# Transposes of the residual into PSUM banks 4 to 7 at two points of the second block's layer loop: order and waits

A Trainium2 kernel in raw Bass, reviewed for correctness before it was run.

## The reference

~~~python
import jax, jax.numpy as jnp
from jax import lax
import numpy as np
D_MODEL = 1024
BATCH = 1
SEQ = 256
DEPTH = 1
POOL_WIDTH = D_MODEL // 2
POOL_WINDOWS = (2, 4, 8, 16)
N_POOL_GROUPS = len(POOL_WINDOWS)
POOL_GROUP = POOL_WIDTH // N_POOL_GROUPS
N_HEADS = 8
HEAD_DIM = 64
ATTN_WIDTH = N_HEADS * HEAD_DIM
MOBA_BLOCK = 256
MOBA_TOPK = 3
Q_CHUNK = 32
D_FF = 4 * D_MODEL
N_BRANCHES = 2
IN_WIDTH = POOL_WIDTH + 3 * ATTN_WIDTH + N_BRANCHES * D_MODEL
EPS = 1e-6
NEG = -1e30
def rmsnorm(x, g):
    xf = x.astype(jnp.float32)
    y = xf * lax.rsqrt(jnp.mean(xf * xf, axis=-1, keepdims=True) + EPS) * g.astype(jnp.float32)
    return y.astype(x.dtype)
def alibi_slopes(n_heads):
    return jnp.asarray(2.0 ** (-8.0 * np.arange(1, n_heads + 1) / n_heads), dtype=jnp.float32)
def pool_mixer(p, pool_w, pool_scale):
    pf = p.astype(jnp.float32)
    B, S, _ = pf.shape
    cs = jnp.concatenate([jnp.zeros_like(pf[:, :1]), jnp.cumsum(pf, axis=1)], axis=1)
    t = jnp.arange(S)
    outs = []
    for g, w in enumerate(POOL_WINDOWS):
        sl = slice(g * POOL_GROUP, (g + 1) * POOL_GROUP)
        lo = jnp.maximum(t + 1 - w, 0)
        win_sum = cs[:, 1:, sl] - cs[:, lo, sl]
        count = jnp.minimum(t + 1, w).astype(jnp.float32)[None, :, None]
        outs.append(win_sum / count - pf[:, :, sl])
    y = jnp.stack(outs, axis=2)
    y = jnp.einsum('bsgc,gcd->bsgd', y, pool_w.astype(jnp.float32))
    y = y.reshape(B, S, POOL_WIDTH) * pool_scale.astype(jnp.float32)
    return y.astype(p.dtype)
def moba_attention(q, k, v):
    B, S, H, Dh = q.shape
    nb = -(-S // MOBA_BLOCK)
    s_pad = nb * MOBA_BLOCK
    qf = q.transpose(0, 2, 1, 3).astype(jnp.float32) * (HEAD_DIM ** -0.5)
    pad = ((0, 0), (0, 0), (0, s_pad - S), (0, 0))
    kf = jnp.pad(k.transpose(0, 2, 1, 3).astype(jnp.float32), pad)
    vf = jnp.pad(v.transpose(0, 2, 1, 3).astype(jnp.float32), pad)
    kb = kf.reshape(B, H, nb, MOBA_BLOCK, Dh)
    vb = vf.reshape(B, H, nb, MOBA_BLOCK, Dh)
    slope = alibi_slopes(H)[None, :, None, None]
    t = jnp.arange(S)
    qblk = t // MOBA_BLOCK
    k_sel = min(MOBA_TOPK, nb - 1)
    if k_sel > 0:
        kmean = jnp.mean(kb, axis=3)
        gate = jnp.einsum('bhsd,bhnd->bhsn', qf, kmean)
        past = jnp.arange(nb)[None, :] < qblk[:, None]
        gate = jnp.where(past[None, None], gate, NEG)
        _, sel = lax.top_k(gate, k_sel)
    else:
        sel = jnp.zeros((B, H, S, 0), dtype=jnp.int32)
    n_chunks = S // Q_CHUNK
    q_c = qf.reshape(B, H, n_chunks, Q_CHUNK, Dh).transpose(2, 0, 1, 3, 4)
    sel_c = sel.reshape(B, H, n_chunks, Q_CHUNK, k_sel).transpose(2, 0, 1, 3, 4)
    bi = jnp.arange(B)[:, None, None]
    hi = jnp.arange(H)[None, :, None]
    kpos_in = jnp.arange(MOBA_BLOCK)
    def chunk_attn(args):
        c, qc, selc = args
        tq = c * Q_CHUNK + jnp.arange(Q_CHUNK)
        own = (c * Q_CHUNK) // MOBA_BLOCK
        k_own = lax.dynamic_slice_in_dim(kf, own * MOBA_BLOCK, MOBA_BLOCK, axis=2)
        v_own = lax.dynamic_slice_in_dim(vf, own * MOBA_BLOCK, MOBA_BLOCK, axis=2)
        ks = own * MOBA_BLOCK + kpos_in
        dist = (tq[:, None] - ks[None, :]).astype(jnp.float32)
        s_own = jnp.einsum('bhqd,bhkd->bhqk', qc, k_own) - slope * dist[None, None]
        s_own = jnp.where((ks[None, :] <= tq[:, None])[None, None], s_own, NEG)
        scores = [s_own]
        idxs = []
        for j in range(k_sel):
            idx = selc[..., j]
            kg = kb[bi, hi, idx]
            kpos = idx[..., None] * MOBA_BLOCK + kpos_in
            d = (tq[None, None, :, None] - kpos).astype(jnp.float32)
            s = jnp.einsum('bhqd,bhqkd->bhqk', qc, kg) - slope * d
            s = jnp.where((idx < own)[..., None], s, NEG)
            scores.append(s)
            idxs.append(idx)
        p = jax.nn.softmax(jnp.concatenate(scores, axis=-1), axis=-1)
        out = jnp.einsum('bhqk,bhkd->bhqd', p[..., :MOBA_BLOCK], v_own)
        for j, idx in enumerate(idxs):
            vg = vb[bi, hi, idx]
            pj = p[..., (j + 1) * MOBA_BLOCK:(j + 2) * MOBA_BLOCK]
            out = out + jnp.einsum('bhqk,bhqkd->bhqd', pj, vg)
        return out
    out = lax.map(chunk_attn, (jnp.arange(n_chunks), q_c, sel_c))
    out = out.transpose(1, 0, 3, 2, 4).reshape(B, S, H * Dh)
    return out.astype(q.dtype)
def first_inputs(seed: int = 0) -> dict:
    key = jax.random.key(seed)
    ks = jax.random.split(key, 16)
    f32 = jnp.float32
    def nrm(k, shape, fan_in):
        return jax.random.normal(k, shape, f32) * (fan_in ** -0.5)
    def gain(k, shape):
        return 1.0 + 0.02 * jax.random.normal(k, shape, f32)
    L = DEPTH
    return {
        "x": jax.random.normal(ks[0], (BATCH, SEQ, D_MODEL), f32),
        "norm_mix_pre": gain(ks[1], (L, D_MODEL)),
        "w_in": nrm(ks[2], (L, D_MODEL, IN_WIDTH), D_MODEL),
        "b_gate": 0.01 * jax.random.normal(ks[3], (L, N_BRANCHES * D_MODEL), f32),
        "pool_w": nrm(ks[4], (L, N_POOL_GROUPS, POOL_GROUP, POOL_GROUP), POOL_GROUP),
        "pool_scale": gain(ks[5], (L, POOL_WIDTH)),
        "w_branch_pool": nrm(ks[6], (L, POOL_WIDTH, D_MODEL), POOL_WIDTH),
        "w_branch_attn": nrm(ks[7], (L, ATTN_WIDTH, D_MODEL), ATTN_WIDTH),
        "w_out": nrm(ks[8], (L, D_MODEL, D_MODEL), D_MODEL),
        "norm_mix_post": gain(ks[9], (L, D_MODEL)),
        "norm_mlp_pre": gain(ks[10], (L, D_MODEL)),
        "w_up": nrm(ks[11], (L, D_MODEL, D_FF), D_MODEL),
        "w_down": nrm(ks[12], (L, D_FF, D_MODEL), D_FF),
        "norm_mlp_post": gain(ks[13], (L, D_MODEL)),
    }
def first_block(x, norm_mix_pre, w_in, b_gate, pool_w, pool_scale, w_branch_pool, w_branch_attn, w_out,
              norm_mix_post, norm_mlp_pre, w_up, w_down, norm_mlp_post):
    B, S, _ = x.shape
    h = x
    o_q = POOL_WIDTH
    o_k = o_q + ATTN_WIDTH
    o_v = o_k + ATTN_WIDTH
    o_g = o_v + ATTN_WIDTH
    for l in range(DEPTH):
        u = rmsnorm(h, norm_mix_pre[l])
        z = u @ w_in[l]
        p = z[..., :o_q]
        q = z[..., o_q:o_k].reshape(B, S, N_HEADS, HEAD_DIM)
        k = z[..., o_k:o_v].reshape(B, S, N_HEADS, HEAD_DIM)
        v = z[..., o_v:o_g].reshape(B, S, N_HEADS, HEAD_DIM)
        g = z[..., o_g:] + b_gate[l]
        g_pool, g_attn = g[..., :D_MODEL], g[..., D_MODEL:]
        y_pool = pool_mixer(p, pool_w[l], pool_scale[l]) @ w_branch_pool[l]
        y_attn = moba_attention(q, k, v) @ w_branch_attn[l]
        m = jax.nn.sigmoid(g_pool) * y_pool + jax.nn.sigmoid(g_attn) * y_attn
        h = h + rmsnorm(m @ w_out[l], norm_mix_post[l])
        u2 = rmsnorm(h, norm_mlp_pre[l])
        a = jnp.square(jax.nn.relu(u2 @ w_up[l]))
        h = h + rmsnorm(a @ w_down[l], norm_mlp_post[l])
    return h
DEPTH_2 = 2
MIX_WIDTH = D_MODEL
CONV_WIDTH = MIX_WIDTH // 2
ATT_WIDTH = MIX_WIDTH - CONV_WIDTH
N_ATT_HEADS = ATT_WIDTH // HEAD_DIM
N_CONV_GROUPS = CONV_WIDTH // HEAD_DIM
CONV_K = 3
N_MEM = 256
N_XHEADS = 4
XHEAD_DIM = D_MODEL // N_XHEADS
D_FF_2 = 2816
Q_BLOCK = 128
IN_COLS = 3 * CONV_WIDTH + 3 * ATT_WIDTH + N_ATT_HEADS
SPLITS = [CONV_WIDTH, 2 * CONV_WIDTH, 3 * CONV_WIDTH,
          3 * CONV_WIDTH + ATT_WIDTH, 3 * CONV_WIDTH + 2 * ATT_WIDTH,
          3 * CONV_WIDTH + 3 * ATT_WIDTH]
def rmsnorm_2(x, g):
    xf = x.astype(jnp.float32)
    y = xf * lax.rsqrt(jnp.mean(xf * xf, axis=-1, keepdims=True) + EPS)
    return (y * g.astype(jnp.float32)).astype(x.dtype)
def swiglu(h, w_gu, w_down):
    gate, up = jnp.split(h @ w_gu, 2, axis=-1)
    return (jax.nn.silu(gate) * up) @ w_down
def causal_depthwise_conv(u, w):
    kern = w[:, None, :].astype(u.dtype)
    return lax.conv_general_dilated(
        u, kern, window_strides=(1,), padding=[(CONV_K - 1, 0)],
        dimension_numbers=('NWC', 'WIO', 'NWC'), feature_group_count=u.shape[-1])
def forgetting_attention(q, k, v, log_f):
    B, S, H, Dh = q.shape
    nb = S // Q_BLOCK
    scale = Dh ** -0.5
    c = jnp.cumsum(log_f, axis=1).transpose(0, 2, 1)
    qb = q.reshape(B, nb, Q_BLOCK, H, Dh).transpose(1, 0, 3, 2, 4)
    cqb = c.reshape(B, H, nb, Q_BLOCK).transpose(2, 0, 1, 3)
    kpos = jnp.arange(S)
    def block(args):
        i, q_i, cq_i = args
        s = jnp.einsum('bhqd,bkhd->bhqk', q_i, k,
                       preferred_element_type=jnp.float32) * scale
        s = s + cq_i[..., None] - c[:, :, None, :]
        qpos = i * Q_BLOCK + jnp.arange(Q_BLOCK)
        mask = kpos[None, :] <= qpos[:, None]
        s = jnp.where(mask, s, -jnp.inf)
        p = jax.nn.softmax(s, axis=-1)
        return jnp.einsum('bhqk,bkhd->bqhd', p.astype(v.dtype), v)
    out = lax.map(block, (jnp.arange(nb), qb, cqb))
    return out.transpose(1, 0, 2, 3, 4).reshape(B, S, H * Dh)
def memory_cross_attention(h, m, w_q, w_kv, w_o):
    B, S, _ = h.shape
    M = m.shape[1]
    q = (h @ w_q).reshape(B, S, N_XHEADS, XHEAD_DIM)
    k, v = jnp.split(m @ w_kv, 2, axis=-1)
    k = k.reshape(B, M, N_XHEADS, XHEAD_DIM)
    v = v.reshape(B, M, N_XHEADS, XHEAD_DIM)
    s = jnp.einsum('bshd,bmhd->bhsm', q, k,
                   preferred_element_type=jnp.float32) * (XHEAD_DIM ** -0.5)
    p = jax.nn.softmax(s, axis=-1)
    o = jnp.einsum('bhsm,bmhd->bshd', p.astype(v.dtype), v).reshape(B, S, D_MODEL)
    return o @ w_o
def second_inputs(seed: int = 0) -> dict:
    key = jax.random.key(seed)
    ks = jax.random.split(key, 24)
    f32 = jnp.float32
    def w(k, shape, fan_in):
        return jax.random.normal(k, shape, f32) * (fan_in ** -0.5)
    def gain(k, shape):
        return 1.0 + 0.1 * jax.random.normal(k, shape, f32)
    return {
        "x": jax.random.normal(ks[0], (BATCH, SEQ, D_MODEL), f32),
        "mem": jax.random.normal(ks[1], (BATCH, N_MEM, D_MODEL), f32),
        "g_ffn1": gain(ks[2], (DEPTH_2, D_MODEL)),
        "w_ffn1_gu": w(ks[3], (DEPTH_2, D_MODEL, 2 * D_FF_2), D_MODEL),
        "w_ffn1_down": w(ks[4], (DEPTH_2, D_FF_2, D_MODEL), D_FF_2),
        "g_mix": gain(ks[5], (DEPTH_2, D_MODEL)),
        "w_mix_in": w(ks[6], (DEPTH_2, D_MODEL, IN_COLS), D_MODEL),
        "w_conv": w(ks[7], (DEPTH_2, CONV_K, CONV_WIDTH), CONV_K),
        "b_f": 2.0 + 0.5 * jax.random.normal(ks[8], (DEPTH_2, N_ATT_HEADS), f32),
        "g_conv_out": gain(ks[9], (DEPTH_2, CONV_WIDTH)),
        "g_att_out": gain(ks[10], (DEPTH_2, ATT_WIDTH)),
        "w_mix_out": w(ks[11], (DEPTH_2, MIX_WIDTH, D_MODEL), MIX_WIDTH),
        "g_xattn": gain(ks[12], (DEPTH_2, D_MODEL)),
        "g_mem": gain(ks[13], (DEPTH_2, D_MODEL)),
        "w_xq": w(ks[14], (DEPTH_2, D_MODEL, D_MODEL), D_MODEL),
        "w_xkv": w(ks[15], (DEPTH_2, D_MODEL, 2 * D_MODEL), D_MODEL),
        "w_xo": w(ks[16], (DEPTH_2, D_MODEL, D_MODEL), D_MODEL),
        "g_ffn2": gain(ks[17], (DEPTH_2, D_MODEL)),
        "w_ffn2_gu": w(ks[18], (DEPTH_2, D_MODEL, 2 * D_FF_2), D_MODEL),
        "w_ffn2_down": w(ks[19], (DEPTH_2, D_FF_2, D_MODEL), D_FF_2),
        "g_final": gain(ks[20], (D_MODEL,)),
    }
def second_block(x, mem, g_ffn1, w_ffn1_gu, w_ffn1_down, g_mix, w_mix_in, w_conv, b_f,
              g_conv_out, g_att_out, w_mix_out, g_xattn, g_mem, w_xq, w_xkv, w_xo,
              g_ffn2, w_ffn2_gu, w_ffn2_down, g_final):
    B, S, _ = x.shape
    for l in range(DEPTH_2):
        x = x + 0.5 * swiglu(rmsnorm_2(x, g_ffn1[l]), w_ffn1_gu[l], w_ffn1_down[l])
        h = rmsnorm_2(x, g_mix[l])
        z = h @ w_mix_in[l]
        zb, zc, zv, zq, zk, zval, zf = jnp.split(z, SPLITS, axis=-1)
        y_conv = zb * causal_depthwise_conv(zc * zv, w_conv[l])
        log_f = jax.nn.log_sigmoid((zf + b_f[l]).astype(jnp.float32))
        q = zq.reshape(B, S, N_ATT_HEADS, HEAD_DIM)
        k = zk.reshape(B, S, N_ATT_HEADS, HEAD_DIM)
        v = zval.reshape(B, S, N_ATT_HEADS, HEAD_DIM)
        y_att = forgetting_attention(q, k, v, log_f)
        y = jnp.concatenate([rmsnorm_2(y_conv, g_conv_out[l]),
                             rmsnorm_2(y_att, g_att_out[l])], axis=-1)
        x = x + y @ w_mix_out[l]
        x = x + memory_cross_attention(rmsnorm_2(x, g_xattn[l]), rmsnorm_2(mem, g_mem[l]),
                                       w_xq[l], w_xkv[l], w_xo[l])
        x = x + 0.5 * swiglu(rmsnorm_2(x, g_ffn2[l]), w_ffn2_gu[l], w_ffn2_down[l])
    return rmsnorm_2(x, g_final)
def setup_inputs(seed=0):
    out = dict(first_inputs(seed))
    for name, value in second_inputs(seed + 1).items():
        if name != "x":
            out[name + "_2"] = value
    return out
def reference(
    x, norm_mix_pre, w_in, b_gate, pool_w, pool_scale, w_branch_pool, w_branch_attn, w_out,
    norm_mix_post, norm_mlp_pre, w_up, w_down, norm_mlp_post, mem_2, g_ffn1_2, w_ffn1_gu_2,
    w_ffn1_down_2, g_mix_2, w_mix_in_2, w_conv_2, b_f_2, g_conv_out_2, g_att_out_2, w_mix_out_2,
    g_xattn_2, g_mem_2, w_xq_2, w_xkv_2, w_xo_2, g_ffn2_2, w_ffn2_gu_2, w_ffn2_down_2,
    g_final_2,
):
    x = first_block(
        x, norm_mix_pre, w_in, b_gate, pool_w, pool_scale, w_branch_pool, w_branch_attn, w_out,
        norm_mix_post, norm_mlp_pre, w_up, w_down, norm_mlp_post,
    )
    return second_block(
        x, mem_2, g_ffn1_2, w_ffn1_gu_2, w_ffn1_down_2, g_mix_2, w_mix_in_2, w_conv_2, b_f_2,
        g_conv_out_2, g_att_out_2, w_mix_out_2, g_xattn_2, g_mem_2, w_xq_2, w_xkv_2, w_xo_2,
        g_ffn2_2, w_ffn2_gu_2, w_ffn2_down_2, g_final_2,
    )
_drawn_inputs = setup_inputs
def setup_inputs(seed=0):
    import zlib
    import numpy as np
    out = dict(_drawn_inputs(seed))
    spreads = {}
    factors = {'b_gate': 8.0,
     'pool_scale': 2.986,
     'norm_mix_post': 2.843,
     'norm_mlp_pre': 3.272,
     'norm_mlp_post': 3.352,
     'g_xattn_2': 7.108,
     'g_mem_2': 4.807}
    for name, (base, spread) in spreads.items():
        noise = np.random.default_rng([zlib.crc32(name.encode()), seed]).standard_normal(out[name].shape)
        drawn = base * np.exp(spread * noise) if base else spread * noise
        out[name] = __import__('jax').numpy.asarray(drawn.astype(out[name].dtype))
    for name, factor in factors.items():
        out[name] = (out[name] * factor).astype(out[name].dtype)
    return out
~~~

## The kernel before

This version failed with a data race:

~~~text
PsumBankConflict: PSUM bank conflict (core 0): PE WRITE(ps) and the earlier DVE READ(ps) both use PSUM bank 5, partitions 0-31, and nothing orders them: the earlier instruction is DVE instruction #322 and engine PE is only synchronized with DVE instructions through #321. Two engines may not access one 2048-byte PSUM bank within the same 32-partition quadrant at the same time, reads included and whether or not their bytes overlap (here partitions 0-127 on DVE and 0-127 on PE): the bank is one single-ported RAM per partition and the hardware does not arbitrate. On trn2 the NEFF runs to completion and NRT reports TRAINIUM_NC_ERROR_TYPE_PSUM_COLLISION (NRT_EXEC_COMPLETED_WITH_ERR, code 1004), a colliding read can return corrupted data and a colliding Activation or DVE write is mostly dropped; measured for every pairing of a PE write, an Activation read or write and a DVE read or write in one block, clean across quadrants and across banks. Order the two with a semaphore wait, or put them on different banks. (neuron-cc's scheduler fences such pairs, in a pass concourse does not run; Tile serializes the accesses to each PSUM bank.)
[cut]
~~~

Parts that the change does not touch are left out, as marked.

~~~python
from contextlib import ExitStack
import numpy as np
import concourse.bass as bass
from concourse import mybir
F32 = mybir.dt.float32
F32R = mybir.dt.float32r
ALU = mybir.AluOpType
ACT = mybir.ActivationFunctionType
AX = mybir.AxisListType
P = 128
D = 1024
S = 256
TOK = S // P
KT = D // P
BT = KT // 2
HEADS, DH = 8, 64
PAIRS = HEADS // 2
XH, XDH = 4, 256
POOL_WINDOWS = (2, 4, 8, 16)
LAYERS = 2
EPS = 1e-6
NEG = -1e30
BIG = 3e38
F_COLS = KT * 2 * HEADS
F_STEP, F_LOW = 64, 32
WARM_X, WARM_FIRST, WARM_NORM = 3, 3, 5
UNIT = 2048
RING = 3
TRI = 3 * P
# ... lines 30 to 33 left out
FB = 11
FFN = 3 * FB
MID = 33
LAYER = 2 * FFN + MID
TOTAL = B1_UNITS + LAYERS * LAYER
AHEAD = TOTAL + 2
# ... lines 40 to 49 left out
L_PE = ["S0", "PT0", "PV0", "S1", "PT1", "PV1", "S2", "PT2", "PV2", "S3", "PT3", "PV3", "To", "ssq",
        "XQ2", "SX0", "SX1", "SX2", "PX0", "SX3", "PX1", "PX2", "PX3"]
L_ACT = ["fexp", "fln", "v", "cT_hi", "zc", "exp0", "exp1", "zb", "exp2", "exp3", "yc_hi", "ysq",
         "oT_hi", "V1", "xqT0", "xexp0", "xexp1", "xexp2", "xexp3", "PX2", "PX3"]
L_DVE = ["inv_sq", "qT", "bcol", "kT", "f_lo", "f_hi", "f", "fabs", "logf", "cum", "cT", "pad", "soft0", "rinv0", "PT0", "zcs", "u", "O0", "soft1",
# ... lines 55 to 70 left out
def program(nc, x, mem, stream, cols, consts, sel, poolmat, poolw, gate_bias, post_gain, final_gain, out):
    with ExitStack() as ctx:
        def sb(name, shape, dt=F32):
            return ctx.enter_context(nc.sbuf_tensor(name, shape, dt))
        def sem(name):
            return ctx.enter_context(nc.semaphore(name))
        def tiles2(ap):
            return ap.rearrange("p (k n) -> p k n", k=2)
        res = sb("res", [P, TOK, D])
        xT = sb("xT", [P, KT, 2, S], F32R)
        xT_hi, xT_lo = xT[:, :, 0, :], xT[:, :, 1, :]
# ... lines 82 to 149 left out
        ps = ctx.enter_context(nc.psum_tensor("ps", [P, 8, 512], F32))
# ... lines 151 to 161 left out
        quarter_ready = sem("quarter_ready")
        res_ready = sem("res_ready")
        turn_T = sem("turn_T")
        turn_hi, turn_lo = sem("turn_hi"), sem("turn_lo")
# ... lines 166 to 181 left out
        T_FFN, T_MEM, T_MIX, T_CONV, T_ATT, T_XAT = range(6)
        SQ_TILE = (0, 0, 4)
        PER_LAYER_RES, PER_LAYER_TURN, PER_LAYER_QUARTERS, PER_LAYER_SUMS = 16, 6 * BT, 15, 10
# ... lines 185 to 190 left out
        def rs(tile, t):
            return stat[:, tile, 4 + t:5 + t]
        def res_of(l, i):
            return l * PER_LAYER_RES + (8 + 4 * i + 4)
        def turns_before(l, i):
# ... lines 196 to 220 left out
        def _(sp):
            def load(r3, c):
                if not (isinstance(r3, int) and 3 * r3 + c < RING):
                    sp.wait_ge(unit_lo, upto_unit(r3, c - RING))
                if isinstance(r3, int):
                    src = stream[(3 * r3 + c) % TOTAL]
                else:
                    src = stream[bass.ds(r3 * RING + c, 1)].rearrange("a p n -> p (a n)")
                sp.dma_start(raw[:, slot(c), :], src).then_inc(unit_landed[slot(c)], 16)
            for half in range(2):
                cs = slice(half * 512, half * 512 + 512)
                sp.dma_start(res[:, :, cs], x[:, :, cs]).then_inc(x_in[half], 16)
            for c in range(RING):
                load(0, c)
# ... lines 235 to 258 left out
        def _(pe):
# ... lines 260 to 264 left out
            def wide(r3, c, part, banks, tiles=None, first=False):
# ... lines 266 to 269 left out
                if first:
                    for wait, x_, w, start, stop in ((lambda k: pe.wait_ge(*((first_hi, k + 1) if k < 3 else (unit_hi, 1))),
                                                      xT_hi, wh, True, False),
                                                     (lambda k: pe.wait_ge(turn_lo, k // 2 + 1), xT_lo, wh, False, False),
                                                     (lambda k: pe.wait_ge(*((first_lo, k + 1) if k < 3 else (unit_lo, 1))),
                                                      xT_hi, wl, False, False)):
                        for k in range(4):
                            wait(k)
                            for t in range(TOK):
                                last = mm(ps[:, banks[t], :], x_[:, k, t * P:(t + 1) * P], w[:, k, :], start and k == 0, stop)
# ... lines 280 to 326 left out
            def flipped(r3, c, part, banks, tiles=None, half_sem=None):
# ... lines 328 to 345 left out
                if part == 0:
                    for k in range(4):
# ... lines 348 to 350 left out
                        elif k % 2 == 0:
# ... lines 352 to 356 left out
                            for k_ in (k, k + 1):
                                for f in range(4):
                                    last = mm(out(f), wh[:, k_, tile(f)], xT_lo[:, k_, :], False, False)
                else:
                    if tiles is not None:
                        pe.wait_ge(turn_lo, tiles + BT)
# ... lines 363 to 368 left out
            def merged(r3, c, part, b, tiles=None, half_sem=None, between=None):
# ... lines 370 to 385 left out
                if part == 0:
                    if tiles is not None:
# ... lines 388 to 396 left out
                        pe.wait_ge(turn_lo, tiles + 2)
                    last = some(range(0 if tiles is None else 2, 4), range(4))
                else:
                    if tiles is not None:
                        pe.wait_ge(turn_lo, tiles + BT)
# ... lines 402 to 408 left out
            def inv_turn(stat_i, tile=T_FFN, bank=4):
# ... lines 410 to 413 left out
                last.then_inc(inv_T, 1)
            def turn(src, banks, wait=None):
                for k in range(KT):
                    if wait is not None:
                        wait(k)
                    for t in range(TOK):
                        last = nc.tensor.transpose(ps[:, banks[k // 2], (k % 2) * S + t * P:(k % 2) * S + (t + 1) * P],
# ... lines 421 to 423 left out
            def turn_half(src, banks, k0):
# ... lines 425 to 428 left out
                return last
            def turn_res(banks, before):
                for half in range(2):
                    for t in range(TOK):
                        pe.wait_ge(res_ready, before + 2 * half + t + 1)
                        for k in range(4 * half, 4 * half + 4):
                            last = nc.tensor.transpose(ps[:, banks[k // 2], (k % 2) * S + t * P:(k % 2) * S + (t + 1) * P],
                                                       res[:, t, k * P:(k + 1) * P], ident)
                            if t == 1 and k % 2 == 1:
                                last.then_inc(turn_T, 1)
# ... lines 439 to 464 left out
            A, B, N, U = (0, 1), (2, 3), (4, 5, 6, 7), (0, 1, 2, 3)
            BB = lambda n: b_dve.upto(n)
            pe.wait_ge(set_ready, 2)
            warm(WARM_X)
            pe.wait_ge(ident_in, 16)
            turn(res, N, wait=lambda k: pe.wait_ge(x_in[k // 4], 16))
            warm(WARM_FIRST)
            wide(0, 0, 0, A, tiles=0, first=True)
# ... lines 473 to 477 left out
            for g in range(4):
                o = ps[:, 6 + g // 2, (g % 2) * S:(g % 2) * S + S]
                pm = pmat if g < 2 else pmat2
                o0 = (g % 2) * TRI
                mm(o, p_tok[:, 0, g * P:(g + 1) * P], pm[:, o0:o0 + S], True, False)
# ... lines 483 to 494 left out
            for i in range(8):
# ... lines 496 to 502 left out
                wide(0, 8 + i, i % 2, (A, B)[hp % 2])
                if i % 2 == 0:
                    if hp:
                        pe.wait_ge(b_dve.sem, BB(f"PT{hp - 1}"))
                        values(hp - 1).then_inc(b_pe.sem, b_pe.one(f"PV{hp - 1}"))
                    scores(hp, False).then_inc(b_pe.sem, b_pe.one(f"S{hp}"))
                else:
                    pe.wait_ge(b_act.sem, b_act.upto(f"exp{hp}"))
                    prob_turn(hp).then_inc(b_pe.sem, b_pe.one(f"PT{hp}"))
            pe.wait_ge(b_dve.sem, BB("gate3"))
            def values3():
                pe.wait_ge(b_dve.sem, BB("PT3"))
                values(3).then_inc(b_pe.sem, b_pe.one("PV3"))
            tall(0, 16, 0, 0, True, False, sT_hi, sT_lo, between=values3)
            pe.wait_ge(b_dve.sem, BB("O3"))
            turn_half(o_tok, (6, 7), 0).then_inc(b_pe.sem, b_pe.one("To"))
            tall(0, 17, 2, 0, False, True, sT_hi, sT_lo)
            pe.wait_ge(b_dve.sem, BB("oT_lo"))
            tall(0, 18, 4, 4, True, False, sT_hi, sT_lo)
            tall(0, 19, 6, 4, False, True, sT_hi, sT_lo)
            turn(m_tok, (0, 1, 2, 3), wait=lambda k: pe.wait_ge(b_dve.sem, BB("mh0" if k < 4 else "mh1")))
            for i in range(4):
                tall(0, 20 + i, 2 * i, 4, i == 0, i == 3, xT_hi, xT_lo, tiles=BT)
            warm(WARM_NORM)
            turn_res(U, 0)
            def up(r3, c, jr, j, tiles=None):
                if tiles is not None:
                    merged(r3, c, 0, 4, tiles)
                    merged(r3, c + 1, 1, 4, tiles, half_done, norm_rows)
                    return
                if j == 1:
                    pe.wait_ge(inv_ready, 3)
                else:
                    pe.wait_ge(half_summed, 2 * (jr + j))
                merged(r3, c, 0, 0)
                merged(r3, c + 1, 1, 0, None, half_done)
            def down1(r3, c, jr, j, tile, start=False, stop=False):
                pe.wait_ge(sq_lo, jr + j + 1)
                tall(r3, c, tile, 4, start, False, sT_hi, sT_lo)
                tall(r3, c + 1, tile + 2, 4, False, stop, sT_hi, sT_lo)
            c0 = B1_UNITS - B1_MLP
            def norm_rows():
                inv_turn(ST_NORM1, bank=0)
                inv_turn(ST_MEM, T_MEM, 1)
            up(0, c0, 0, 0, tiles=2 * BT)
            up(0, c0 + 2, 0, 1)
            down1(0, c0 + 4, 0, 0, 0, start=True)
            with pe.Fori(0, 2) as r:
                for b in range(3):
                    c = c0 + 6 + 4 * b
                    up(r * 4, c, r * 3, b + 2)
                    down1(r * 4, c + 2, r * 3, b + 1, SQ_TILE[(b + 2) % 3])
            down1(0, c0 + 30, 0, 7, SQ_TILE[2], stop=True)
            warm(WARM_NORM)
            pe.wait_ge(set_ready, 3)
            with pe.Fori(0, LAYERS) as l:
                def ffn(which, base):
                    L3 = l * (LAYER // 3)
                    fb = l * (2 * FB)
                    f0 = which * FB
                    before = res_of(l, -1 if which == 0 else 2)
                    turn_res(U, before - 4)
                    tl = turns_before(l, 0 if which == 0 else 5)
                    def gate_up(r3, c, jr, j, tiles=None):
                        if tiles is not None:
                            merged(r3, c, 0, 4, tiles)
                            merged(r3, c + 1, 1, 4, tiles, gate_done,
                                   lambda: inv_turn(in_layer(l, (ST_FFN1, ST_FFN2)[which]), bank=0))
                            return
                        if j == 1 and isinstance(jr, int):
                            pe.wait_ge(inv_ready, l * 3 + (4, 6)[which])
                        else:
                            pe.wait_ge(gate_summed, fb + jr + (f0 + j))
                            pe.wait_ge(up_summed, fb + jr + (f0 + j))
                        merged(r3, c, 0, 0)
                        merged(r3, c + 1, 1, 0, None, gate_done)
                    def down(r3, c, jr, j, start=False, stop=False, k0=0):
                        pe.wait_ge(hid_lo, fb + jr + (f0 + j + 1))
                        tall(r3, c, k0, 4, start, stop, sT_hi, sT_lo)
                    gate_up(L3, base, 0, 0, tiles=tl)
                    gate_up(L3, base + 2, 0, 1)
                    down(L3, base + 4, 0, 0, start=True)
                    with pe.Fori(1, FB - 2) as j:
                        gate_up(L3 + j, base + 2, j, 1)
                        down(L3 + j, base + 4, j, 0)
                    gate_up(L3, base + FFN - 4, 0, FB - 1)
                    down(L3, base + FFN - 2, 0, FB - 2)
                    down(L3, base + FFN - 1, 0, FB - 1, stop=True, k0=2)
                def wait_act(n):
                    pe.wait_ge(l_act.sem, l_act.upto(n, l))
                def wait_dve(n):
                    pe.wait_ge(l_dve.sem, l_dve.upto(n, l))
                ffn(0, B1_UNITS)
                L3 = l * (LAYER // 3)
                m0 = B1_UNITS + FFN
                turn_res(N, res_of(l, 0) - 4)
                tl = turns_before(l, 1)
                flipped(L3, m0, 0, A, tiles=tl)
                flipped(L3, m0 + 1, 1, A, tiles=tl)
                inv_turn(in_layer(l, ST_MIX), T_MIX, 6)
                flipped(L3, m0 + 2, 0, B)
                flipped(L3, m0 + 3, 1, B)
                pe.wait_ge(unit_lo, upto_unit(L3, m0 + 4))
                for k in range(KT):
                    fw = w_hi[:, slot(m0 + 4), k * F_STEP:k * F_STEP + P]
                    mm(ps[:, 4, 0:S], fw, xT_hi[:, k, :], k == 0, False)
                    last = mm(ps[:, 4, 0:S], fw, xT_lo[:, k, :], False, k == KT - 1)
                last.then_inc(unit_used, 1)
                wait_dve("qT")
                wide(L3, m0 + 5, 0, A)
                wide(L3, m0 + 6, 1, A)
                wait_dve("kT")
                flipped(L3, m0 + 7, 0, B)
                flipped(L3, m0 + 8, 1, B)
                wait_dve("cT")
                scores(0, True).then_inc(l_pe.sem, l_pe.one("S0"))
                wait_act("v")
                flipped(L3, m0 + 9, 0, A)
                wait_act("exp0")
                prob_turn(0).then_inc(l_pe.sem, l_pe.one("PT0"))
                flipped(L3, m0 + 10, 1, A)
                wait_dve("PT0")
                values(0).then_inc(l_pe.sem, l_pe.one("PV0"))
                scores(1, True).then_inc(l_pe.sem, l_pe.one("S1"))
                wait_act("zc")
                flipped(L3, m0 + 11, 0, B)
                wait_act("exp1")
                prob_turn(1).then_inc(l_pe.sem, l_pe.one("PT1"))
                flipped(L3, m0 + 12, 1, B)
                wait_dve("PT1")
                values(1).then_inc(l_pe.sem, l_pe.one("PV1"))
                scores(2, True).then_inc(l_pe.sem, l_pe.one("S2"))
                pe.wait_ge(mem_in, l * 16 + 32)
                def mem_wait(k):
                    if k == 4:
                        wait_act("zb")
                turn(mem_tok, (6, 7, 2, 3), wait=mem_wait)
                tl = turns_before(l, 2)
                wait_dve("u")
                flipped(L3, m0 + 13, 0, A, tiles=tl)
                wait_act("exp2")
                prob_turn(2).then_inc(l_pe.sem, l_pe.one("PT2"))
                flipped(L3, m0 + 14, 1, A, tiles=tl)
                wait_dve("PT2")
                values(2).then_inc(l_pe.sem, l_pe.one("PV2"))
                scores(3, True).then_inc(l_pe.sem, l_pe.one("S3"))
                flipped(L3, m0 + 15, 0, B)
                wait_act("exp3")
                prob_turn(3).then_inc(l_pe.sem, l_pe.one("PT3"))
                flipped(L3, m0 + 16, 1, B)
                wait_dve("PT3")
                values(3).then_inc(l_pe.sem, l_pe.one("PV3"))
                wait_dve("KT0")
                wide(L3, m0 + 17, 0, A)
                wait_dve("O3")
                turn_half(o_tok, (4, 5), 0).then_inc(l_pe.sem, l_pe.one("To"))
                wide(L3, m0 + 18, 1, A)
                wait_dve("KT1")
                wide(L3, m0 + 19, 0, B)
                wide(L3, m0 + 20, 1, B)
                wait_dve("V0")
                for t in range(TOK):
                    last = mm(ps[:, 0, 2 * t:2 * t + 2], ysum[:, t * P:(t + 1) * P], ones[:, 0:2], True, True)
                last.then_inc(l_pe.sem, l_pe.one("ssq"))
                wait_dve("ycT_lo")
                wait_dve("oT_lo")
                tall(L3, m0 + 21, 0, 4, True, False, sT_hi, sT_lo)
                tall(L3, m0 + 22, 2, 4, False, True, sT_hi, sT_lo)
                wait_dve("ssq")
                wait_act("V1")
                tall(L3, m0 + 23, 4, 0, True, False, sT_hi, sT_lo)
                tall(L3, m0 + 24, 6, 0, False, True, sT_hi, sT_lo)
                turn_res(N, res_of(l, 1) - 4)
                tl = turns_before(l, 3)
                flipped(L3, m0 + 25, 0, A, tiles=tl)
                flipped(L3, m0 + 26, 1, A, tiles=tl)
                flipped(L3, m0 + 27, 0, B)
                l_pe.one("XQ2")
                flipped(L3, m0 + 28, 1, B, half_sem=l_pe.sem)
                def x_scores(h):
                    if h == 0:
                        wait_act("xqT0")
                    elif h > 1:
                        wait_dve(f"xqT{h - 1}")
                    for t in range(TOK):
                        for k in range(2):
                            last = mm(ps[:, h, t * S:(t + 1) * S], xqT[:, 2 * h + k, t * P:(t + 1) * P],
                                      kTx[:, 2 * h + k, :], k == 0, k == 1)
                    last.then_inc(l_pe.sem, l_pe.one(f"SX{h}"))
                def x_turn(h):
                    wait_dve(f"xn{h}")
                    for m in range(2):
                        for t in range(TOK):
                            last = nc.tensor.transpose(ps[:, 4 + h, m * S + t * P:m * S + (t + 1) * P],
                                                       Pb[:, h, t * S + m * P:t * S + (m + 1) * P], ident)
                    last.then_inc(l_pe.sem, l_pe.one(f"PX{h}"))
                def x_values(h):
                    if h < 2:
                        wait_dve(f"PX{h}")
                    else:
                        wait_act(f"PX{h}")
                    for d in range(2):
                        for m in range(2):
                            last = mm(ps[:, h, d * S:(d + 1) * S], Vx[:, m, h * XDH + d * P:h * XDH + (d + 1) * P],
                                      PTb[:, h, m * S:(m + 1) * S], m == 0, m == 1)
                    last.then_inc(turn_T, 1)
                x_scores(0)
                x_scores(1)
                x_scores(2)
                x_turn(0)
                x_scores(3)
                x_turn(1)
                x_values(0)
                x_turn(2)
                x_values(1)
                x_turn(3)
                x_values(2)
                x_values(3)
                tl = turns_before(l, 4)
                for i in range(4):
                    tall(L3, m0 + 29 + i, 2 * i, 4, i == 0, i == 3, xT_hi, xT_lo, tiles=tl)
                ffn(1, B1_UNITS + FFN + MID)
            b_pe.closed()
            l_pe.closed()
        @block.scalar
        def _(act):
            copy, square, exp = ACT.Copy, ACT.Square, ACT.Exp
            def round_unit(r3, c, width=UNIT):
                act.wait_ge(unit_landed[slot(c)], landed(r3, c))
                if not (isinstance(r3, int) and c < RING):
                    act.wait_ge(unit_used, upto_unit(r3, c - RING))
                nc.scalar.activation(w_hi[:, slot(c), 0:width], raw[:, slot(c), 0:width], copy).then_inc(unit_hi, 1)
            def turn_round(before, banks, gain):
                for b in range(BT):
                    act.wait_ge(turn_T, before + b + 1)
                    if gain is None:
                        last = nc.scalar.activation(xT_hi[:, 2 * b:2 * b + 2, :], tiles_of(banks[b]), copy)
                    else:
                        for k in (2 * b, 2 * b + 1):
                            last = nc.scalar.activation(xT_hi[:, k, :], tiles_of(banks[b])[:, k % 2, :], copy,
                                                        scale=gain[:, k:k + 1])
                    last.then_inc(turn_hi, 1)
            def squares(src, tile, before):
                for t in range(TOK):
                    if t or not isinstance(before, int) or before:
                        act.wait_ge(sums, before + t)
                    ap = src(t)
                    out_ = scratch[:, 0:ap.free_size()]
                    if len(ap.shape) == 3:
                        out_ = out_.rearrange("p (a n) -> p a n", a=ap.shape[1])
                    nc.scalar.activation(out_, ap, square, accum_out=stat[:, tile, t:t + 1]).then_inc(sums, 1)
            def product_squares(i, last_unit, before):
                for q in range(4):
                    if q < 3:
                        act.wait_ge(quarter_ready, 3 * i + q + 1)
                    else:
                        act.wait_ge(unit_used, upto_unit(*last_unit))
                    act.wait_ge(sums, before + q)
                    nc.scalar.activation(scratch[:, 0:512], ps[:, 4 + q, :], square, scale=D ** -0.5,
                                         accum_out=part[:, q:q + 1]).then_inc(sums, 1)
            def probs(hp):
                for e in range(2):
                    h = 2 * hp + e
                    for t, (o0, nk) in enumerate(((0, P), (P, S))):
                        pr = Pb[:, 2 * (hp % 2) + e, o0:o0 + nk]
                        last = nc.scalar.activation(pr, pr, exp, scale=-1.0, bias=soft[:, 0, 8 * t + h:8 * t + h + 1],
                                                    accum_out=soft[:, 1, 8 * t + h:8 * t + h + 1])
                return last
            A, B, N, U = (0, 1), (2, 3), (4, 5, 6, 7), (0, 1, 2, 3)
            res_t = lambda t: res[:, t, :]
            def used(r3, c):
                act.wait_ge(unit_used, upto_unit(r3, c))
# ... lines 775 to 791 left out
            for k in range(4):
                nc.scalar.activation(w_hi[:, 0, k * 512:(k + 1) * 512], raw[:, 0, k * 512:(k + 1) * 512],
                                     copy).then_inc(first_hi if k < 3 else unit_hi, 1)
            round_unit(0, 1)
            act.wait_ge(table_ready, 1)
# ... lines 797 to 800 left out
            act.wait_ge(rstd, rstd_done(ST_X))
            did1(projected(A, lambda t: p_tok[:, t, :], T_FFN), "p")
            round_unit(0, 4)
            round_unit(0, 5)
            round_unit(0, 6)
            act.wait_ge(mem_in, 16)
            squares(lambda t: mem_tok[:, t, :], T_MEM, 2)
            act.wait_ge(sel_in_sbuf, 16)
            nc.scalar.activation(sel_r[:], sel_in, copy).then_inc(sel_ready, 1)
# ... lines 810 to 817 left out
            used(0, 7)
            did1(projected(B, lambda t: v_tok[:, t, :], T_FFN), "v")
            round_unit(0, 10)
            for hp in range(PAIRS):
# ... lines 822 to 847 left out
            def half_cross(r3, c, jr, j, half, b=0):
                if half == 0:
                    act.wait_ge(half_done, jr + j + 1)
                else:
                    used(r3, c + 1)
                if half == 0 and (j or not isinstance(jr, int)):
# ... lines 854 to 884 left out
            with act.Fori(0, LAYERS) as l:
# ... lines 886 to 892 left out
                def ffn(which, base):
# ... lines 894 to 897 left out
                    g = colsL[:, (L_FFN1, L_FFN2)[which]:][:, 0:KT]
                    turn_round(turns_before(l, 0 if which == 0 else 5), U, g)
                    round_unit(L3, base + 2)
                    squares(res_t, T_FFN, sums_of(l, (0, 4)[which]) - 2)
# ... lines 902 to 968 left out
                used(L3, m0 + 6)
                did(projected(A, lambda t: v_tok[:, t, :], T_MIX), "v")
                unit(9)
                wait_dve("cum")
# ... lines 973 to 1005 left out
                did(last, "oT_hi")
                squares(lambda t: o_tok[:, t, :], T_ATT, sums_of(l, 2) - 2)
                unit(20)
                unit(21)
                unit(22)
                used(L3, m0 + 20)
                did(projected(B, lambda t: Vx[:, t, 512:1024], T_MEM), "V1")
                for i in range(23, 27):
                    unit(i)
# ... lines 1015 to 1038 left out
            for t in range(TOK):
                act.wait_ge(res_ready, res_of(LAYERS, -1) - 1 + t)
                act.wait_ge(sums, sums_of(LAYERS, 0) - 2 + t)
                nc.scalar.activation(scratch[:], res[:, t, :], square, accum_out=stat[:, T_XAT, t:t + 1]).then_inc(sums, 1)
            act.wait_ge(fin_gain, 1)
            act.wait_ge(rstd, rstd_done(ST_LAYER + LAYERS * NST))
            nc.scalar.activation(out_tok[:, 0, :], out_tok[:, 0, :], copy, scale=rs(T_XAT, 0)).then_inc(fin_ready[0], 1)
        @block.vector
        def _(dve):
# ... lines 1048 to 1057 left out
            def turn_rest(before, banks, gain):
                for b in range(BT):
                    dve.wait_ge(turn_hi, before + b + 1)
                    if gain is None:
                        last = rest(xT_lo[:, 2 * b:2 * b + 2, :], tiles_of(banks[b]), xT_hi[:, 2 * b:2 * b + 2, :])
                    else:
                        for k in (2 * b, 2 * b + 1):
                            last = rest(xT_lo[:, k, :], tiles_of(banks[b])[:, k % 2, :], xT_hi[:, k, :], gain[:, k:k + 1])
# ... lines 1066 to 1094 left out
            A, B, N, U = (0, 1), (2, 3), (4, 5, 6, 7), (0, 1, 2, 3)
# ... lines 1096 to 1111 left out
            for k in range(4):
                if k < 3:
                    dve.wait_ge(first_hi, k + 1)
                else:
                    dve.wait_ge(unit_hi, 1)
                cs = slice(k * 512, (k + 1) * 512)
                nc.vector.tensor_tensor(w_lo[:, 0, cs], raw[:, 0, cs], w_hi[:, 0, cs].bitcast(F32),
                                        sub).then_inc(first_lo if k < 3 else unit_lo, 1)
            for c in range(1, 4):
                rest_unit(0, c)
# ... lines 1122 to 1140 left out
            for hp in range(PAIRS):
# ... lines 1142 to 1144 left out
                dve.wait_ge(alibi_ready, hp + 1)
                did1(maxima(hp, lambda e: alibi[hp % 2][:, e * TRI:(e + 1) * TRI]), f"soft{hp}")
                rest_unit(0, 11 + 2 * hp)
                used(0, 9 + 2 * hp)
# ... lines 1149 to 1174 left out
            for q in range(4):
                half, t = divmod(q, TOK)
                if q < 3:
                    dve.wait_ge(quarter_ready, 3 + q + 1)
                else:
                    used(0, 19)
                did1(nc.vector.tensor_tensor(PTb[:, q, :], gates[2 + half][:, t, :], ps[:, 4 + q, :], mul), f"m2q{q}")
# ... lines 1182 to 1189 left out
            def post_norm(n, gain, name, before):
# ... lines 1191 to 1194 left out
                def onto(q):
                    half, t = divmod(q, TOK)
                    r = res[:, t, half * 512:half * 512 + 512]
                    stt(out=r, in0=Pb[:, q, :], scalar=rs(T_MIX, t), in1=r, op0=mul, op1=add).then_inc(res_ready, 1)
                dve.wait_ge(gpost_in, 16)
                scaled(0)
# ... lines 1201 to 1266 left out
            with dve.Fori(0, LAYERS) as l:
# ... lines 1268 to 1276 left out
                def onto_res(i, last_unit, base, scale):
                    for q in range(4):
                        half, t = divmod(q, TOK)
                        if q < 3:
                            dve.wait_ge(quarter_ready, quarter_of(l, i, q))
                        else:
                            used(*last_unit)
                        r = res[:, t, half * 512:half * 512 + 512]
                        stt(out=r, in0=ps[:, base + q, :], scalar=scale(t), in1=r, op0=mul, op1=add).then_inc(res_ready, 1)
                def ffn(which, base):
                    fb = l * (2 * FB)
                    f0 = which * FB
                    turn_rest(turns_before(l, 0 if which == 0 else 5), U, colsL[:, (L_FFN1, L_FFN2)[which]:][:, 0:KT])
                    rest_unit(L3, base + 1)
                    rest_unit(L3, base + 2)
# ... lines 1292 to 1333 left out
                    rest_unit(L3, base + FFN)
                    onto_res((0, 4)[which], (L3, base + FFN - 1), 4, lambda t: rs(T_FFN, t))
                dve.wait_ge(cols_ready, l + 1)
                ffn(0, B1_UNITS)
# ... lines 1338 to 1377 left out
                def masked(hp):
                    return maxima(hp, lambda e: mask)
                wait_pe("S0")
                did(nc.vector.memset(uT[:, :, 0:2], 0.0), "pad")
# ... lines 1382 to 1410 left out
                def conv(tap):
                    for c in range(4):
                        w = colsL[:, L_WCONV + 4 * tap + c:L_WCONV + 4 * tap + c + 1]
                        src = uT[:, c, tap:tap + S]
                        if tap == 0:
                            last = nc.vector.tensor_scalar(accT[:, c, :], src, w, None, mul)
                        else:
                            last = stt(out=accT[:, c, :], in0=src, scalar=w, in1=accT[:, c, :], op0=mul, op1=add)
                    return last
# ... lines 1420 to 1465 left out
                used(L3, m0 + 18)
                did(projected(A, lambda t: Vx[:, t, 0:512], T_MEM), "V0")
                unit(21)
                unit(22)
# ... lines 1470 to 1475 left out
                for half in range(2):
                    for t in range(TOK):
                        r = res[:, t, half * 512:half * 512 + 512]
                        last = stt(out=r, in0=ps[:, 4 + 2 * half + t, :], scalar=rs(T_CONV, t), in1=r, op0=mul, op1=add)
                did(last, "resconv")
                wait_own("resconv")
                unit(25)
                onto_res(2, (L3, m0 + 24), 0, lambda t: rs(T_ATT, t))
                turn_rest(turns_before(l, 3), N, colsL[:, L_XAT:L_XAT + KT])
                for i in range(26, 31):
# ... lines 1486 to 1520 left out
                for i in range(31, 34):
                    unit(i)
                onto_res(3, (L3, m0 + 32), 4, lambda t: 1.0)
                ffn(1, B1_UNITS + FFN + MID)
            l_dve.closed()
            dve.wait_ge(gfin_in, 16)
            for t in range(TOK):
                dve.wait_ge(res_ready, res_of(LAYERS, -1) - 1 + t)
                nc.vector.tensor_tensor(out_tok[:, t, :], res[:, t, :], gfin[:], mul).then_inc(fin_gain, 1)
            dve.wait_ge(fin_gain, 2)
            dve.wait_ge(rstd, rstd_done(ST_LAYER + LAYERS * NST))
            nc.vector.tensor_scalar(out_tok[:, 1, :], out_tok[:, 1, :], rs(T_XAT, 1), None, mul).then_inc(fin_ready[1], 1)
        @block.gpsimd
        def _(pool):
# ... lines 1535 to 1540 left out
            def statistic(i, tile, width):
                total, mean, inv = (stat[:, tile, 2 * i_:2 * i_ + 2] for i_ in range(3))
                nc.gpsimd.tensor_tensor(mean, total, consts2[:, 0 if width == D else 1, :], ALU.mult).then_inc(rstd, 1)
                pool.wait_ge(rstd, rstd_done(i) - 2)
                nc.gpsimd.tensor_tensor(mean, mean, consts2[:, 2, :], ALU.add).then_inc(rstd, 1)
# ... lines 1546 to 1577 left out
            with pool.Fori(0, LAYERS) as l:
                pool.wait_ge(turn_lo, turns_before(l, 0))
                nc.gpsimd.tensor_copy(colsL[:], colsA[:, bass.ds(l * L_COLS + C_B1, L_COLS)]).then_inc(cols_ready, 1)
                for i, (tile, n_sum, width) in enumerate((
                        (T_FFN, 0, D), (T_MIX, 1, D), (T_ATT, 2, 512), (T_CONV, None, 512), (T_XAT, 3, D), (T_FFN, 4, D))):
                    if n_sum is None:
                        pool.wait_ge(l_dve.sem, l_dve.upto("ssq", l))
                    else:
                        pool.wait_ge(sums, sums_of(l, n_sum))
                    statistic(in_layer(l, i), tile, width)
# ... lines 1588 to 1596 left out
def _stream(a):
    w = a["w_in"][0]
    units = [_wide(w[:, 512 * i:512 * i + 512]) for i in range(8)]
    units += [_tall(a["w_branch_pool"][0]), _tall(a["w_branch_attn"][0]), _tall(a["w_out"][0])]
    up = lambda j: _wide(a["w_up"][0][:, 512 * j:512 * j + 512])
    down = lambda j: _tall(a["w_down"][0][512 * j:512 * j + 512])
    units.append(up(0))
    for j in range(1, B1_FB):
        units += [up(j), down(j - 1)]
    units.append(down(B1_FB - 1))
    for l in range(LAYERS):
        def ffn(gu, dn):
            f = FB * 256
            g = lambda j: _wide(np.concatenate([gu[:, 256 * j:256 * j + 256], gu[:, f + 256 * j:f + 256 * j + 256]], 1))
            d = lambda j: _tall(dn[256 * j:256 * j + 256])
            out = [g(0)]
            for j in range(1, FB):
# ... lines 1614 to 1616 left out
        w = a["w_mix_in_2"][l]
        block = lambda i: _wide(w[:, 512 * i:512 * i + 512])
        forget = np.zeros((1, P, UNIT), np.float32)
        fw = w[:, 3072:].reshape(KT, P, HEADS).transpose(1, 0, 2)
# ... lines 1621 to 1649 left out
def kernel(**a):
# ... lines 1651 to 1655 left out
    for l in range(LAYERS):
        group += [_columns(a[n][l]) for n in ("g_ffn1_2", "g_mix_2", "g_mem_2", "g_xattn_2", "g_ffn2_2",
                                              "g_conv_out_2", "g_att_out_2")]
        group += [_columns(a["w_conv_2"][l].reshape(-1)), np.broadcast_to(a["b_f_2"][l], (P, HEADS))]
    rows = lambda v: np.broadcast_to(v.reshape(1, -1), (P, v.size))
    arrays = {
        "x": a["x"].reshape(TOK, P, D).transpose(1, 0, 2),
# ... lines 1663 to 1675 left out
    aps = [nc.dram_tensor(k, v.shape, F32, kind="ExternalInput").ap() for k, v in arrays.items()]
    out = nc.dram_tensor("out", (TOK, P, D), F32, kind="ExternalOutput").ap()
# ... lines 1678 to 1681 left out
~~~

## The change

The PE transposes the residual `res` before the mixer and before the cross-attention of each layer, so that ACT and DVE can split it into `xT_hi` and `xT_lo`. At these two places the transposes go to the N banks (4 to 7). The call now uses the general `turn` helper with a wait per column tile: the first four tiles start once both tokens of the first half are in `res`, the last four once the second half is. The FFNs keep the finer `turn_res`, because they transpose into banks 0 to 3.

~~~diff
--- before.py
+++ after.py
@@ -594,9 +594,9 @@
                     pe.wait_ge(l_dve.sem, l_dve.upto(n, l))
                 ffn(0, B1_UNITS)
                 L3 = l * (LAYER // 3)
                 m0 = B1_UNITS + FFN
-                turn_res(N, res_of(l, 0) - 4)
+                turn(res, N, wait=lambda k: pe.wait_ge(res_ready, res_of(l, 0) - (2 if k < 4 else 0)))
                 tl = turns_before(l, 1)
                 flipped(L3, m0, 0, A, tiles=tl)
                 flipped(L3, m0 + 1, 1, A, tiles=tl)
                 inv_turn(in_layer(l, ST_MIX), T_MIX, 6)
@@ -671,9 +671,9 @@
                 wait_dve("ssq")
                 wait_act("V1")
                 tall(L3, m0 + 23, 4, 0, True, False, sT_hi, sT_lo)
                 tall(L3, m0 + 24, 6, 0, False, True, sT_hi, sT_lo)
-                turn_res(N, res_of(l, 1) - 4)
+                turn(res, N, wait=lambda k: pe.wait_ge(res_ready, res_of(l, 1) - (2 if k < 4 else 0)))
                 tl = turns_before(l, 3)
                 flipped(L3, m0 + 25, 0, A, tiles=tl)
                 flipped(L3, m0 + 26, 1, A, tiles=tl)
                 flipped(L3, m0 + 27, 0, B)
~~~

## The check

The check is the build for the chip, then a run in the instruction-level simulator with its race detector on. The run must end, and the outputs must be finite and agree with the reference within bounds. The ways it can end:

A. it passes
B. a data race: two accesses to the same memory (SBUF, PSUM or DRAM) that nothing orders, a PSUM bank conflict among them
C. a semaphore race: a wait that different increments can meet, or an increment or clear that is not ordered with a wait and can change what the wait sees
D. deadlock or hang: instructions wait on each other for ever, whether the build finds the cycle, the simulator stops, or the run times out
E. NaN or inf turns up in an output or on the way
F. wrong values: finite, but they differ from the reference by more than the check allows
G. a read of memory that was never written or still holds another tile's data, or an access out of bounds
H. the build refuses the kernel: no space, an operand or instruction that the hardware rules do not allow, or a check of the builder such as low-precision accumulation
I. the chip stops the program with an error

## The review, before the run

**The old conflict, and whether it is closed.** `turn_res` with half 0, t 0 waited for one `res_ready` increment and then wrote tiles k = 0..3, which are banks `N[0]` and `N[1]`, that is 4 and 5. After `ffn(0, ...)`, DVE runs `onto_res(0, ..., 4, ...)`, whose quarter q reads `ps[:, base + q, :]`. Quarter 1 reads bank 5, and the PE was ordered only behind quarter 0. This matches the message (bank 5, one DVE instruction short).

The new wait is `res_of(l, 0) - (2 if k < 4 else 0)`. `res_of(l, 0)` is 16l + 12. FFN 1 raises `res_ready` from 16l + 8 to 16l + 12.
- k < 4 waits for 16l + 10, so quarters 0 and 1 (banks 4, 5) have been read before banks 4 and 5 are written.
- k >= 4 waits for 16l + 12, so quarters 2 and 3 (banks 6, 7) are finished as well.

The same numbers order the SBUF side. Quarters 0 and 1 are half 0 of tokens 0 and 1, exactly columns 0 to 511 that k < 4 reads. The rest follows for half 1. Trip l = 1 only shifts everything by 16.

**Second place.** `onto_res(2, (L3, m0 + 24), 0, ...)` reads banks 0 to 3, so it cannot meet the N banks. The earlier reader of banks 4 to 7 is the `resconv` loop. It does not touch `res_ready`, but it precedes `onto_res(2)` on DVE, with `wait_own("resconv")` between. Reaching 16l + 14 therefore implies that `resconv` is over. The old form was already safe here, and the new wait is stricter.

**Remaining `turn_res(U, ...)` calls.** They write banks 0 to 3 while `onto_res` reads 4 to 7 (base 4 for FFN 2 and for cross-attention). After FFN 2 and after cross-attention the earlier users of 0 to 3 are finished: `hid_lo` covers the gate and up sums, and `turn_lo` covers the `x_values` results. `merged(r3, c, 0, 4, tiles)` writes the upper banks only after `turn_res` has waited for all four quarters.

**Counts.** `turn` must give four `turn_T` increments, as `turn_res` does. Its tail is not shown, but `turn(m_tok, ...)` followed by `tiles=BT`, then `2 * BT` for the MLP, fits four per call. A layer's sum is 4 × 6 = 24 = `6 * BT`. `res_ready` rises 16 per layer and ends at 40, which agrees with `res_of(LAYERS, -1)`.

**Deadlock.** DVE's quarters need `quarter_ready`, `used(...)` and the row statistics, all from PE work issued before this call or from other engines. `unit(25)` needs a ring slot freed by `m0 + 22`, which is also earlier. The old form waited for the same final value, and DVE's quarters need nothing from these transposes, so nothing new can block.

**After the transposes.** `turn_round` waits per bank on `turn_T`, and `turn_rest` waits on `turn_hi`, so PE, ACT and DVE take each bank in turn. With k outermost, a bank is whole after its second k. `flipped(..., tiles=tl)` waits for `turn_lo` before `inv_turn(..., 6)` reuses bank 6. A and B do not overlap N.

**Types, scope, numerics.** `turn(res, N, wait=...)` is already called in the first block, so operand shapes and dtype are accepted. The lambda runs inside the Fori where `l` is live, and register expressions of this form are already used in waits. The values transposed are unchanged.

**Least trust.** The old run stopped at about the end of the first FFN of layer 0. The mixer, the cross-attention and the second trip were therefore not exercised in that run, and several of their helpers (`scores`, `values`, `prob_turn`) are not shown. The visible parts are consistent: the `L_PE` order matches the emitted order through `PX3`, and `x_values` waits for the `PX` copies before banks are reused.

Chances: A 0.84, B 0.07, C 0.01, D 0.03, E 0.01, F 0.02, G 0.01, H 0.01, I 0.00.

Forecast: A.

## The result

The version passed the check. It also gave the right result on a Trainium2 chip.

## Why

The earlier run is the decisive evidence. It stopped on "PE WRITE(ps) and the earlier DVE READ(ps) both use PSUM bank 5", with the PE ordered only through DVE instruction #321 while the read was #322. The diff changes two calls on the PE and nothing else, and the new version passes.

**First place, before the mixer.** The last readers of banks 4 to 7 are the four quarters of `onto_res((0, 4)[which], (L3, base + FFN - 1), 4, ...)` on DVE. Quarter q reads `ps[:, base + q, :]`, so the quarters read banks 4, 5, 6 and 7 in turn, and each raises `res_ready` by one when it completes. By `res_of`, the count goes from 16l + 8 to 16l + 12.

The old `turn_res` waited for `before + 2 * half + t + 1`. For half 0 and t 0 that is 16l + 9, which proves quarter 0 only. It then wrote k = 0 to 3, that is banks 4 and 5. Bank 5 still belonged to quarter 1. One missing DVE instruction is exactly what the message reports.

The new line is `turn(res, N, wait=lambda k: pe.wait_ge(res_ready, res_of(l, 0) - (2 if k < 4 else 0)))`. Tiles k = 0 to 3 wait for 16l + 10, so quarters 0 and 1 have left banks 4 and 5. Tiles k = 4 to 7 wait for 16l + 12, so banks 6 and 7 are free too.

**The same counter guards two things.** It says that `res` holds the new values, and that the PSUM bank has been read. For the SBUF data the old wait was fine: token 0 of half 0 was written by quarter 0. For the banks it was too early, because one token's transposes spread over two banks. The new wait covers both uses: quarters 0 and 1 are also both tokens of columns 0 to 511.

**Second place, before the cross-attention.** `onto_res(2, (L3, m0 + 24), 0, ...)` reads banks 0 to 3. Banks 4 to 7 were last read by the `resconv` loop, which does not touch `res_ready`. On DVE, `wait_own("resconv")` stands before `onto_res(2, ...)`, so any of that call's increments implies that `resconv` has finished. By this reading the old call was already safe here. A version with only the first call changed was not run.

**Why the FFNs can keep `turn_res`.** They write U, banks 0 to 3, while the preceding `onto_res`, where there is one, reads base 4; the first FFN of layer 0 follows `post_norm`, whose `onto` adds from `Pb` in SBUF. So the fine wait lets the PE write no bank that the counted quarters read; the earlier users of banks 0 to 3 have to be ordered by other waits.

**What follows the transposes.** `flipped(L3, m0 + 1, 1, A, tiles=tl)` precedes `inv_turn(in_layer(l, ST_MIX), T_MIX, 6)`. `flipped` with part 1 and tiles waits for `turn_lo` at `tiles + BT`, so DVE has read all N banks before bank 6 is written again.

**Small slips that would break it.** Subtracting 3 instead of 2 in the first call restores the fault in bank 5 and, since `turn` takes both tokens of each k, also lets the second token's lower half of `res` be read too early. Subtracting 1 for k >= 4 leaves quarter 3 open: bank 7 could be written while it is read, and the second token's upper half of `res` could be read too early. Neither was run.

**Not settled.** The message names no loop trip, so that the failure fell in the first one is an inference. The tail of `turn`, with its `turn_T` increments, is among the lines left out; the pass shows that its counts fit. What the coarser wait costs in time is not shown.

## On a chip

The Trainium skill, "PSUM — Partial Sum Buffer", says that the hardware neither arbitrates nor stalls on a bank collision, that the run completes with status 1004, and that near the edge of the overlap reads can be wrong even without the error. A chip run alone could therefore miss an unordered pair; here the simulator's race detector found none and the chip gave the right result. How often the chip was run and how fast the kernel is are not shown.

## The review in hindsight

The forecast was A and the check passed. The deciding step was to map quarters to banks and set them against the semaphore: "k < 4 waits for 16l + 10, so quarters 0 and 1 (banks 4, 5) have been read before banks 4 and 5 are written". It first explained the old message with the same numbers, which tied the change to its cause.

The second useful step was to look for a reader of banks 4 to 7 that does not count on `res_ready`. It found `resconv` and closed it by DVE order and `wait_own("resconv")`. It also checked why the remaining `turn_res(U, ...)` calls cannot meet the same conflict.

One statement is firmer than its support: "The old run stopped at about the end of the first FFN of layer 0". The message gives the bank and a DVE instruction number, not a trip. The bank and the order of the code make the first trip likely, but the number was not counted out. The forecast did not depend on it.

## What to carry to other kernels

When one semaphore means both that data has arrived in SBUF and that a PSUM bank has been read, check the wait for each meaning separately. Write down which bank each counted instruction reads and which banks the next writer touches after each wait. A finer wait that is right for the data can be too early for the banks, as `turn_res` was with banks 4 and 5. On banks that the counted reader does not use, the same helper does not meet that reader, but the other earlier users of those banks still have to be checked. The Trainium skill, "PSUM — Partial Sum Buffer", gives the rule: guard by bank and quadrant, reads included.
